# A change to a kernel

A Trainium2 kernel in Tile. Each change is traced through the code before it is run; then its result is given, and at the end why.

## The inputs

From the reference program:

~~~python
D_MODEL = 1024
BATCH = 1
SEQ = 512
DEPTH = 2
CTX_LEN = 256
GRID_W = 64
N_MIXERS = 3
N_MOD = 9
MACARON_WEIGHT = 0.5
D_FF = 256 * ((8 * D_MODEL // 3 + 255) // 256)
NORM_EPS = 1e-6
ROPE_THETA = 10000.0
Q_BLOCK = 128
DA_HEAD_DIM = 64
DA_HEADS = D_MODEL // (2 * DA_HEAD_DIM)
DA_WIDTH = DA_HEADS * 2 * DA_HEAD_DIM
HG_KEY = 128
HG_VAL = 128
HG_HEADS = D_MODEL // HG_VAL
HG_KW = HG_HEADS * HG_KEY
HG_VW = HG_HEADS * HG_VAL
HG_CHUNK = 64
GQA_HEAD_DIM = 128
GQA_Q_HEADS = D_MODEL // GQA_HEAD_DIM
GQA_KV_HEADS = GQA_Q_HEADS // 4
GQA_GROUP = GQA_Q_HEADS // GQA_KV_HEADS
GQA_Q_W = GQA_Q_HEADS * GQA_HEAD_DIM
GQA_KV_W = GQA_KV_HEADS * GQA_HEAD_DIM
N_DA = (DEPTH + N_MIXERS - 1) // N_MIXERS
N_HG = (DEPTH + N_MIXERS - 2) // N_MIXERS
N_GQA = (DEPTH + N_MIXERS - 3) // N_MIXERS
kernel_name = "hybrid_interleaved_dit_block"
_drawn_inputs = setup_inputs
def setup_inputs(seed: int = 0) -> dict:
    key = jax.random.key(seed)
    ks = jax.random.split(key, 24)
    def nrm(k, shape, scale):
        return scale * jax.random.normal(k, shape, jnp.float32)
    def gain(k, shape):
        return 1.0 + 0.02 * jax.random.normal(k, shape, jnp.float32)
    return {
        "x": nrm(ks[0], (BATCH, SEQ, D_MODEL), 1.0),
        "c": nrm(ks[1], (BATCH, D_MODEL), 1.0),
        "ctx": nrm(ks[2], (BATCH, CTX_LEN, D_MODEL), 1.0),
        "c_ctx": nrm(ks[3], (D_MODEL,), 1.0),
        "w_mod": nrm(ks[4], (DEPTH, D_MODEL, N_MOD * D_MODEL), 0.5 * D_MODEL ** -0.5),
        "b_mod": nrm(ks[5], (DEPTH, N_MOD * D_MODEL), 0.01),
        "norm_g": gain(ks[6], (DEPTH, 6, D_MODEL)),
        "ffn_w_in": nrm(ks[7], (DEPTH, 2, D_MODEL, 2 * D_FF), D_MODEL ** -0.5),
        "ffn_w_out": nrm(ks[8], (DEPTH, 2, D_FF, D_MODEL), D_FF ** -0.5),
        "da_w_qkv": nrm(ks[9], (N_DA, D_MODEL, 3 * DA_WIDTH), D_MODEL ** -0.5),
        "da_lambda": nrm(ks[10], (N_DA, 4, DA_HEAD_DIM), 0.1),
        "da_subln": gain(ks[11], (N_DA, 2 * DA_HEAD_DIM)),
        "da_w_o": nrm(ks[12], (N_DA, DA_WIDTH, D_MODEL), DA_WIDTH ** -0.5),
        "hg_w_in": nrm(ks[13], (N_HG, D_MODEL, 3 * HG_KW + 2 * HG_VW), D_MODEL ** -0.5),
        "hg_lower_bound": nrm(ks[14], (2, DEPTH, HG_KW), 0.5),
        "hg_norm": gain(ks[15], (N_HG, HG_VAL)),
        "hg_w_o": nrm(ks[16], (N_HG, HG_VW, D_MODEL), HG_VW ** -0.5),
        "gqa_w_qkv": nrm(ks[17], (N_GQA, D_MODEL, GQA_Q_W + 2 * GQA_KV_W), D_MODEL ** -0.5),
        "gqa_q_norm": gain(ks[18], (N_GQA, GQA_HEAD_DIM)),
        "gqa_k_norm": gain(ks[19], (N_GQA, GQA_HEAD_DIM)),
        "gqa_w_o": nrm(ks[20], (N_GQA, GQA_Q_W, D_MODEL), GQA_Q_W ** -0.5),
    }
def setup_inputs(seed=0):
    import zlib
    import numpy as np
    out = dict(_drawn_inputs(seed))
    spreads = {}
    factors = {'norm_g': 3.425, 'da_subln': 7.79, 'hg_lower_bound': 5.276, 'hg_norm': 8.0}
    for name, (base, spread) in spreads.items():
        noise = np.random.default_rng([zlib.crc32(name.encode()), seed]).standard_normal(out[name].shape)
        drawn = base * np.exp(spread * noise) if base else spread * noise
        out[name] = jnp.asarray(drawn.astype(out[name].dtype))
    for name, factor in factors.items():
        out[name] = (out[name] * factor).astype(out[name].dtype)
    return out
~~~

## The kernel

This version passes the check below. Parts that the changes do not touch are left out, as marked.

~~~python
import bisect
import math
from contextlib import ExitStack
import concourse.bass as bass
import concourse.tile as tile
from concourse import mybir
from concourse._compat import with_exitstack
F32 = mybir.dt.float32
F32R = mybir.dt.float32r
U32 = mybir.dt.uint32
AF = mybir.ActivationFunctionType
ALU = mybir.AluOpType
AX = mybir.AxisListType
PSUM = bass.MemoryType.PSUM
DRAM = bass.MemoryType.DRAM
P = 128
D = 1024
KC = D // P
NLAT = 512
NCTX = 256
NTOK = NLAT + NCTX
LT = NLAT // P
CT = NCTX // P
NT = LT + CT
DFF = 2816
FC = DFF // P
EPS = 1e-6
HEADS = 8
NPAIR = HEADS // 2
LAM_INIT = 0.8 - 0.6 * math.exp(-0.3 * 0)
GROUPS = [(0, 1), (1, 3), (4, 3), (7, 3), (10, 3), (13, 3), (16, 3), (19, 3)]
# ... lines 32 to 57 left out
):
    nc = tc.nc
    ctx.enter_context(tc.manual_schedule())
    def pool(name, bufs=1, space=None, side=None):
        kw = {}
        if space is not None:
            kw["space"] = space
        if side is not None:
            kw["side"] = side
        return tc.tile_pool(name=name, bufs=bufs, reuse_waits="tile", **kw)
    dram = ctx.enter_context(tc.tile_pool(name="dram", bufs=1, space=DRAM))
# ... lines 69 to 71 left out
    sm = ctx.enter_context(pool("sm", 4))
    cur = {}
    def tmp(shape, dtype=F32):
        return cur["tmp"].tile(shape, dtype, tag="tmp", name="tmp")
# ... lines 76 to 78 left out
    def ps_mm(shape):
        return mmp.tile(shape, F32, tag="mm", name="mm")
    def ps_tp(shape):
        return tpp.tile(shape, F32, tag="tp", name="tp")
    def ps_gv(shape):
        return gvp.tile(shape, F32, tag="gv", name="gv")
    x_d = dram.tile([NT, P, D], F32, name="x_d")
    gg_d = [dram.tile([2, D], F32, name=f"gg_d{i}") for i in range(6)]
    on_d = [[dram.tile([P, NTOK], F32, name=f"on_d{l}_{h}") for h in range(HEADS)] for l in range(2)]
    st_d = {
        (p, w): dram.tile([2, 2, 4, 32, NTOK], F32, name=f"st_d{p}{w}") for p in range(NPAIR) for w in "qk"
    }
    ident = per.tile([P, P], F32, name="ident")
    ones = per.tile([P, 1], F32, name="ones")
    epsc = per.tile([P, 1], F32, name="epsc")
    halfc = per.tile([P, 1], F32, name="halfc")
    cs = per.tile([P, KC, 32], F32, name="cs")
    bm = per.tile([P, 2, 9, KC], F32, name="bm")
    ng = per.tile([P, 2, 6, KC], F32, name="ng")
    modF = per.tile([P, 2, 9, KC, 2], F32, name="modF")
    Af = per.tile([P, 6, KC, 2], F32, name="Af")
    GGf = per.tile([P, 6, 2, KC], F32, name="GGf")
    craw = sm.tile([P, KC, 2], F32, name="craw", bufs=1)
# ... lines 102 to 107 left out
    class Jobs:
        def __init__(self):
            self.jobs = []
            self.pos = {}
            self.loaded = 0
            self.done = 0
            self.raws = {}
            self.res = {}
            self.limit = 0
            self.load_limit = 1 << 30
            self.gates = {}
            self.open = {True}
            self.units = []
        def add(self, key, src, shape, use, gate=None, unit=False):
            self.pos[key] = len(self.jobs)
            if gate is not None:
                self.gates[len(self.jobs)] = gate
            if unit:
                self.units.append(len(self.jobs))
            self.jobs.append((key, src, shape, use))
        def load_to(self, n):
            while self.loaded < min(n, len(self.jobs), self.load_limit):
                key, src, shape, _ = self.jobs[self.loaded]
                r = rawp.tile(shape, F32, tag="raw", name="raw")
                nc.sync.dma_start(out=r, in_=src)
                self.raws[self.loaded] = r
                self.loaded += 1
        def upto(self, n):
            n = min(n, self.limit, len(self.jobs))
            while self.done < n and self.gates.get(self.done, True) in self.open:
                self.load_to(self.done + 1)
                key, _, _, use = self.jobs[self.done]
                self.res[key] = use(self.raws.pop(self.done))
                self.done += 1
                self.load_to(self.done + 3)
        def look(self, key, ahead):
            j = bisect.bisect_right(self.units, self.pos[key]) + ahead - 1
            self.upto(self.units[min(j, len(self.units) - 1)] + 1)
        def need(self, key, ahead=0):
            self.upto(self.pos[key] + 1)
            if ahead:
                self.look(key, ahead)
            return self.res.pop(key)
    J = Jobs()
    def split(dst_hi, dst_lo, src):
        nc.scalar.copy(out=dst_hi, in_=src)
        nc.vector.tensor_tensor(out=dst_lo, in0=src, in1=dst_hi.bitcast(F32), op=ALU.subtract)
    def conv_unit(raw):
        n = raw.shape
        hl = hlp.tile([P, 2] + list(n[1:]), F32R, tag="hl", name="hl")
        split(hl[:, 0], hl[:, 1], raw)
        return hl
    def conv_wo(raw):
        hl = cur["wo"].tile([P, 2, D], F32R, tag="wo", name="wo")
        split(hl[:, 0], hl[:, 1], raw)
        return hl
    def conv_on(l, h):
        def use(raw):
            n = NTOK if l == 0 else NLAT
            o = cur["oT"][:, h] if h < 6 else cur["fp"].tile([P, 2, NTOK], F32R, tag="a", name="oa", bufs=3)
            split(o[:, 0, :n], o[:, 1, :n], raw)
            return o
        return use
    class Mods:
        def __init__(self):
            self.steps = iter(())
            self.left = 0
            self.pend = []
            self.loaded = []
        def start(self, parts, rings):
            self.parts = list(parts)
            self.todo = [(l, part, k) for (l, part) in parts for k in range(KC)]
            self.rings = rings
            self.ri = 0
            self.loaded = []
            self.left = len(parts) * (KC + 3)
            self.steps = self.run()
            for _ in rings:
                self.load()
        def load(self):
            if self.todo:
                l, part, k = self.todo.pop(0)
                pl, tag = self.rings[self.ri % len(self.rings)]
                self.ri += 1
                r = pl.tile([P, D], F32, tag=tag, name="mw", bufs={"mr": 2, "a": 3, "wo": 3}[tag])
                nc.sync.dma_start(out=r, in_=w_mod[l, k * P:(k + 1) * P, part * D:(part + 1) * D])
                self.loaded.append(r)
        def run(self):
            for (l, part) in self.parts:
# ... lines 197 to 232 left out
                if kind == 2:
                    nc.tensor.transpose(g[0:16, 0:128], GGf[:, si].rearrange("p m c -> p (m c)"), ident)
                    gt = sm.tile([16, P], F32, tag="gt", name="gt", bufs=1)
                    nc.vector.tensor_copy(gt, g[0:16, 0:128])
                    nc.gpsimd.dma_start(out=gg_d[si].rearrange("m (c p) -> (m c) p", p=P), in_=gt)
                yield
        def step(self, n=1):
            for _ in range(n):
                if self.left:
                    next(self.steps, None)
                    self.left -= 1
        def pace(self, slots):
            self.step(-(-self.left // max(slots, 1)))
    M = Mods()
    def load_gg(si):
        g = []
        for m in range(2):
            g.append(cur["mr"].tile([P, D], F32, tag="mr", name="gg"))
            nc.gpsimd.dma_start(out=g[m], in_=gg_d[si][m:m + 1, :].to_broadcast([P, D]))
        return g
    def rstd_of(src, n=1024.0):
        junk = tmp([P, D])
        ms = sm.tile([P, 1], F32, tag="ms", name="ms")
        nc.scalar.activation(out=junk, in_=src, func=AF.Square, scale=1.0 / math.sqrt(n), accum_out=ms)
        r = sm.tile([P, 1], F32, tag="rs", name="rs")
        nc.gpsimd.tensor_tensor(out=r, in0=ms, in1=epsc, op=ALU.add)
        nc.gpsimd.tensor_tensor(out=r, in0=r, in1=halfc, op=ALU.pow)
        return r
    class Ticker:
        def __init__(self):
            self.gen = None
            self.acc = 0.0
            self.every = 1.0
        def __call__(self, cost):
            self.acc += cost
            while self.acc >= self.every:
                self.acc -= self.every
                if self.gen is not None:
                    next(self.gen, None)
        def finish(self):
            if self.gen is not None:
                for _ in self.gen:
                    pass
            self.gen = None
    class Events:
        def __init__(self, events):
            self.events = sorted(events, key=lambda e: e[0])
            self.n = 0
        def __call__(self, cost=None):
            self.n += 1
            while self.events and (cost is None or self.events[0][0] <= self.n):
                self.events.pop(0)[1]()
    class Boundary:
        def __init__(self, si, y, xt, gg, nxt, nt, last=False, spill=False):
            self.si, self.y, self.xt, self.gg, self.nxt, self.nt = si, y, xt, gg, nxt, nt
            self.last, self.spill = last, spill
            self.r = {}
            self.r2 = {}
            self.hT = None
            self.units = 0
            self.rest = {}
        def stage_a(self, t):
            self.r[t] = rstd_of(self.y[:, t])
        def stage_b(self, t):
            y = self.y
            nc.vector.scalar_tensor_tensor(
                out=y[:, t], in0=y[:, t], scalar=self.r[t], in1=self.gg[0 if t < LT else 1], op0=ALU.mult, op1=ALU.mult)
            eng = nc.vector if t == self.nt - 1 else nc.gpsimd
            eng.tensor_tensor(out=self.xt[:, t], in0=self.xt[:, t], in1=y[:, t], op=ALU.add)
        def stage_n(self, t):
            xt = self.xt
            if self.last:
                nc.sync.dma_start(out=out[t * P:(t + 1) * P, :], in_=xt[:, t])
                return
            self.r2[t] = rstd_of(xt[:, t])
            if self.spill:
                nc.scalar.dma_start(out=x_d[t], in_=xt[:, t])
        def stage_c(self, t):
            if not self.last:
                nc.scalar.activation(out=self.y[:, t], in_=self.xt[:, t], func=AF.Copy, scale=self.r2[t])
# ... lines 313 to 367 left out
        def stream(self, mm):
            self.advance(2)
            self.flush(-1)
            for j in range(2 * self.nt):
                self.advance(j + 3)
                mm(j // 4, (2 * (j % 4), 2 * (j % 4) + 1))
                self.flush(j)
        def flush(self, j):
            for f, t in self.rest.get(j, ()):
                f(t)
    def new_hT():
        return per.tile([P, KC, 2, NTOK], F32R, tag="hT", name="hT")
    PASSES = ((0, 0), (0, 1), (1, 0))
    def mm_k(ps_ap, w, mv, k, nk=KC):
        for i, (a, b) in enumerate(PASSES):
            nc.tensor.matmul(
                out=ps_ap, lhsT=w[a], rhs=mv[b],
                start=(k == 0 and i == 0), stop=(k == nk - 1 and i == 2))
    def proj(w, hT, pt, a, b, tick=None):
        for k in range(KC):
            mm_k(pt, (w[:, 0, k], w[:, 1, k]), (hT[:, k, 0, a:b], hT[:, k, 1, a:b]), k)
            if tick:
                tick(3 * (b - a) / 2400.0)
    limits = {}
    def unit_src(ap, k=KC):
        return ap.rearrange("p (k f) -> p k f", k=k)
    def add_ffn(l, i):
        for c in range(FC):
            for gu in range(2):
                J.add(("w", l, i, c, gu), unit_src(w_in[l, i, c, gu]), [P, KC, P], conv_unit, unit=True)
            J.add(("wo", l, i, c), w_out[l, i, c * P:(c + 1) * P, :], [P, D], conv_wo,
                  gate=(l, i, [c0 for c0, n in GROUPS if c0 <= c < c0 + n][0]))
        limits["ffn", l, i] = len(J.jobs) + 3
# ... lines 401 to 407 left out
    def add_o(l, tag, wsrc):
        for h in range(HEADS):
            if h == 6:
                limits[tag + "o"] = len(J.jobs)
            n = NTOK if l == 0 else NLAT
            J.add((tag + "on", h), on_d[l][h][:, :n], [P, n], conv_on(l, h))
            J.add((tag + "wo", h), wsrc[h * P:(h + 1) * P, :], [P, D], conv_unit if h < 6 else conv_wo, unit=h < 6)
# ... lines 415 to 428 left out
    add_ffn(1, 1)
    def out_tile(t, aT, wos, y, firstg, tick=None, small=False):
        n = len(aT)
        po = None if small else ps_mm([P, D])
# ... lines 433 to 452 left out
    def ffn(l, i, fp, xt, B0, nt, nxt, mods, last=False, spill=False):
# ... lines 454 to 459 left out
        slots = 2 * FC - 8
        J.open.add((l, i, 0))
        for gi, (c0, gn) in enumerate(GROUPS):
            aT = []
            wos = []
            for c in range(c0, c0 + gn):
# ... lines 466 to 471 left out
                    def part(w, ps, b, ks):
                        sl = slice(256 * b, 256 * b + 256)
                        for k in ks:
                            mm_k(ps[:, sl], (w[:, 0, k], w[:, 1, k]), (B0.hT[:, k, 0, sl], B0.hT[:, k, 1, sl]), k)
                    late = []
                    def mm(b, ks):
                        part(wg, pg, b, ks)
                        if late:
                            part(wu, pu, *late.pop())
                        late.append((b, ks))
                        if b == 1 and ks[0] == 0 and mods:
                            M.start(mods, [(cur["mr"], "mr")] * 2)
                        if b == nt // 2 - 1 and ks[0] == 4:
                            J.look(("w", l, i, c, 1), 1)
# ... lines 486 to 515 left out
                a = fp.tile([P, 2, NTOK], F32R, tag="a", name="a", bufs=3)
# ... lines 517 to 524 left out
        B = Boundary(si, y, xt, gg, nxt, nt, last, spill)
        B.tail(lambda t, T: out_tile(t, aT, wos, y, False, T))
        return B
    def open_ffn(st, i):
        cur["tmp"] = st.enter_context(pool(f"tmp{i}", 3))
        cur["mr"] = st.enter_context(pool(f"mr{i}", 2))
        cur["wo"] = st.enter_context(pool(f"wo{i}", 3))
        cur["fp"] = st.enter_context(pool(f"ffn{i}"))
        return cur["fp"]
    def y_tile():
        return cur["y"].tile([P, NT, D], F32, tag="y", name="y")
    with ExitStack() as st:
# ... lines 537 to 539 left out
        xt = fp.tile([P, NT, D], F32, tag="x", name="xt")
        B0 = Boundary(None, y0, xt, None, 0, NT)
        def load_x(t):
            src = x[t * P:(t + 1) * P, :] if t < LT else xc[(t - LT) * P:(t - LT + 1) * P, :]
            nc.sync.dma_start(out=xt[:, t], in_=src)
# ... lines 545 to 558 left out
        N_, C_ = B0.stage_n, B0.stage_c
        B0.rest = {2: [(N_, 4), (N_, 5)], 3: [(C_, 4), (C_, 5)]}
        B = ffn(0, 0, fp, xt, B0, NT, 1, [(0, q) for q in range(2, 8)], spill=True)
        first = (ps_mm([P, D]), ps_mm([P, D]))
        wu = [J.need(("dqk", 0, 0, ab)) for ab in range(2)]
        def part(ab, b, ks):
            sl = slice(256 * b, 256 * b + 256)
            for k in ks:
                mm_k(first[ab][:, sl], (wu[ab][:, 0, k], wu[ab][:, 1, k]), (B.hT[:, k, 0, sl], B.hT[:, k, 1, sl]), k)
        late = []
        def mm_first(b, ks):
            part(0, b, ks)
            if late:
                part(1, *late.pop())
            late.append((b, ks))
# ... lines 574 to 576 left out
    def o_groups(tag, groups, ykey, nt, tick):
        y = cur[ykey]
        for gi, hs in enumerate(groups):
            aT = []
            wos = []
            for h in hs:
                aT.append(J.need((tag + "on", h)))
                tick(1.0)
                wos.append(J.need((tag + "wo", h)))
                tick(1.0)
            for t in range(nt):
                out_tile(t, aT, wos, y, gi == 0, tick, True)
    lamN = per.tile([P, 1], F32, name="lamN")
    sub8 = per.tile([P, 1], F32, name="sub8")
    lbv = per.tile([P, 2, HEADS], F32, name="lbv")
    oml = per.tile([P, 2, HEADS], F32, name="oml")
    hgn = per.tile([P, 1], F32, name="hgn")
    y_st = ExitStack()
    with ExitStack() as st:
        dp = st.enter_context(pool("da"))
        pst = ExitStack()
        pp = pst.enter_context(pool("dproj"))
        J.limit = limits["da"]
        J.load_limit = limits["do"]
        CSt = pp.tile([P, 2, NLAT], F32, name="CSt")
        nc.sync.dma_start(out=CSt, in_=rope_cs)
        lp = pp.tile([P, 4, 64], F32, tag="rt", name="lp", bufs=3)
        nc.sync.dma_start(out=lp, in_=da_lam.to_broadcast([P, 256]).rearrange("p (a b) -> p a b", a=4))
        nc.sync.dma_start(out=sub8, in_=da_sub)
        nc.sync.dma_start(out=hgn, in_=hg_ng)
        lb = pp.tile([P, 2, 2, HEADS], F32, tag="rt", name="lb", bufs=3)
        nc.sync.dma_start(out=lb, in_=hg_lb)
        lq = sm.tile([P, 2, 64], F32, tag="gt", name="lq", bufs=1)
        lv = lp.rearrange("p (a two) b -> p a two b", two=2)
        nc.vector.tensor_tensor(out=lq, in0=lv[:, :, 0], in1=lv[:, :, 1], op=ALU.mult)
        ls = sm.tile([P, 2], F32, tag="ls", name="ls", bufs=1)
        nc.vector.reduce_sum(out=ls, in_=lq, axis=AX.X)
        le = sm.tile([P, 2], F32, tag="le", name="le", bufs=1)
# ... lines 615 to 618 left out
        lm = sm.tile([P, 2, HEADS], F32, tag="lm", name="lm", bufs=1)
# ... lines 620 to 624 left out
        nc.vector.reciprocal(out=lm, in_=lm)
        for dd in range(2):
            nc.vector.tensor_tensor(out=lb[:, :, dd], in0=lb[:, :, dd], in1=lm, op=ALU.mult)
        nc.vector.tensor_tensor(out=lbv, in0=lb[:, :, 0], in1=lb[:, :, 1], op=ALU.add)
        nc.vector.tensor_tensor(out=lbv, in0=lbv, in1=lb[:, :, 0], op=ALU.subtract)
        nc.vector.tensor_scalar(out=oml, in0=lbv, scalar1=-1.0, scalar2=1.0, op0=ALU.mult, op1=ALU.add)
        stk = {}
        def load_stack(p, j):
            kst = dp.tile([P, NTOK], F32R, tag="kst", name="kst", bufs=3)
            qst = dp.tile([P, 2, NTOK], F32R, tag="qst", name="qst", bufs=3)
            nc.sync.dma_start(out=kst.bitcast(F32), in_=st_d[p, "k"][:, :, j].rearrange("v a i t -> (v a) i t"))
            for v in range(2):
                for dup in range(2):
                    nc.sync.dma_start(out=qst[64 * dup:64 * dup + 64, v].bitcast(F32), in_=st_d[p, "q"][v, :, j])
            stk[p, j] = (kst, qst)
        def attn(p, vh):
            items = [(hh, t) for hh in range(2) for t in range(NT)]
            state = {}
            aTs = {}
            def scores_softmax(hh, t):
                n = NTOK if t < LT else NCTX
                pts = []
                sums = sm.tile([P, 2], F32, tag="sums", name="sums")
                for m in range(2):
                    kst, qst = stk[p, 2 * hh + m]
                    sc = ps_mm([P, D])
                    for v in range(2):
                        lhs = qst[:, v, t * P:(t + 1) * P]
                        if t < LT:
                            nc.tensor.matmul(out=sc[:, 0:NLAT], lhsT=lhs, rhs=kst[:, 0:NLAT], start=(v == 0), stop=(v == 1))
                        nc.tensor.matmul(out=sc[:, n - NCTX:n], lhsT=lhs, rhs=kst[:, NLAT:NTOK], start=(v == 0), stop=(v == 1))
                    mx = sm.tile([P, 1], F32, tag="mx", name="mx")
                    nc.vector.reduce_max(out=mx, in_=sc[:, :n], axis=AX.X)
                    nm = sm.tile([P, 1], F32, tag="nm", name="nm")
                    nc.vector.tensor_scalar(out=nm, in0=mx, scalar1=-0.125, scalar2=None, op0=ALU.mult)
                    pt = dp.tile([P, NTOK], F32, tag="pt", name="pt", bufs=4)
                    nc.scalar.activation(out=pt[:, :n], in_=sc[:, :n], func=AF.Exp, scale=0.125, bias=nm,
                                         accum_out=sums[:, m:m + 1])
                    pts.append(pt)
                state[hh, t] = (pts, sums, n)
            def combine(hh, t):
                pts, sums, n = state[hh, t]
                rc = sm.tile([P, 2], F32, tag="rc", name="rc")
                nc.vector.reciprocal(out=rc, in_=sums)
                c1 = sm.tile([P, 1], F32, tag="c1", name="c1")
                nc.vector.tensor_tensor(out=c1, in0=rc[:, 1:2], in1=lamN, op=ALU.mult)
                nc.vector.tensor_scalar(out=pts[0][:, :n], in0=pts[0][:, :n], scalar1=rc[:, 0:1], scalar2=None, op0=ALU.mult)
                nc.vector.scalar_tensor_tensor(
                    out=pts[0][:, :n], in0=pts[1][:, :n], scalar=c1, in1=pts[0][:, :n], op0=ALU.mult, op1=ALU.add)
            def transp(hh, t):
                pts, _, n = state.pop((hh, t))
                nk = n // P
                if t % 2 == 0:
                    aTs[hh, t // 2] = dp.tile([P, NT, 2, 256], F32R, tag="aT", name="aT", bufs=2)
                aT = aTs[hh, t // 2]
                c = (t % 2) * P
                step = 3 if nk == NT else 2
                for k0 in range(0, nk, step):
                    tp = ps_tp([P, step, P])
                    for kk in range(step):
                        nc.tensor.transpose(tp[:, kk], pts[0][:, (k0 + kk) * P:(k0 + kk + 1) * P], ident)
                    split(aT[:, k0:k0 + step, 0, c:c + P], aT[:, k0:k0 + step, 1, c:c + P], tp)
            ofs = {}
            def av(hh, b):
                aT = aTs.pop((hh, b))
                ot = ps_gv([P, 512])
                ks = list(range(NT)) if b < 2 else [LT, LT + 1]
                for n_, kk in enumerate(ks):
                    for i_, (u, v) in enumerate(PASSES):
                        nc.tensor.matmul(
                            out=ot[:, 0:256], lhsT=vh[hh][:, kk, u], rhs=aT[:, n_, v],
                            start=(n_ == 0 and i_ == 0), stop=(n_ == len(ks) - 1 and i_ == 2))
                if b == 0:
                    ofs[hh] = dp.tile([P, NTOK], F32, tag="of", name="of", bufs=2)
                nc.scalar.copy(out=ofs[hh][:, b * 256:b * 256 + 256], in_=ot[:, 0:256])
            def finish(hh):
                of = ofs.pop(hh)
                r = sm.tile([P, NT], F32, tag="r2", name="r2", bufs=2)
                for (j0, j1) in ((0, LT), (LT, NT)):
                    sq = dp.tile([P, NLAT], F32, tag="sq", name="sq", bufs=1)
                    nc.scalar.activation(out=sq[:, 0:(j1 - j0) * P], in_=of[:, j0 * P:j1 * P], func=AF.Square)
                    yield
                    ot = ps_gv([P, 512])
                    for j in range(j1 - j0):
                        nc.tensor.matmul(out=ot[:, j:j + 1], lhsT=sq[:, j * P:(j + 1) * P], rhs=ones, start=True, stop=True)
                    nc.vector.tensor_scalar(out=r[:, j0:j1], in0=ot[:, 0:j1 - j0], scalar1=1.0 / P, scalar2=EPS,
                                            op0=ALU.mult, op1=ALU.add)
                nc.gpsimd.tensor_tensor(out=r, in0=r, in1=halfc.to_broadcast([P, NT]), op=ALU.pow)
                yield
                for (j0, j1) in ((0, LT), (LT, NT)):
                    ot = ps_gv([P, 512])
                    for j in range(j0, j1):
                        nc.tensor.matmul(out=ot[:, (j - j0) * P:(j - j0 + 1) * P], lhsT=r[:, j:j + 1].to_broadcast([P, P]),
                                         rhs=ident, start=True, stop=True)
                    nc.vector.scalar_tensor_tensor(
                        out=of[:, j0 * P:j1 * P], in0=of[:, j0 * P:j1 * P], scalar=sub8, in1=ot[:, 0:(j1 - j0) * P],
                        op0=ALU.mult, op1=ALU.mult)
                    yield
                nc.sync.dma_start(out=on_d[0][2 * p + hh], in_=of)
# ... lines 724 to 726 left out
            def work():
                if fin and next(fin[0], 1) == 1:
                    fin.pop(0)
            for idx in range(n + 2):
                if 1 <= idx <= n:
                    combine(*items[idx - 1])
                if idx >= 2:
                    h1, t1 = items[idx - 2]
                    transp(h1, t1)
                if idx < n:
                    hh, t = items[idx]
                    scores_softmax(hh, t)
                    if t == NT - 1 and hh == 0:
                        load_stack(p, 3)
                yield
                if avs:
                    h2, b2 = avs.pop()
                    av(h2, b2)
                    if b2 == 2:
                        fin.append(finish(h2))
                else:
                    work()
                if idx >= 2 and t1 % 2 == 1:
                    avs.append((h1, t1 // 2))
                yield
            h2, b2 = avs.pop()
            av(h2, b2)
            fin.append(finish(h2))
# ... lines 755 to 757 left out
        T = Ticker()
        for p in range(NPAIR):
            T.every = 47.0 / 33
            for wi, w in enumerate("qk"):
                ab_t = pp.tile([P, 2, NTOK], F32, tag="ab", name="ab_t")
                for ab in range(2):
                    if p == 0 and wi == 0:
                        nc.scalar.copy(out=ab_t[:, ab], in_=first[ab][:, 0:NTOK])
                        continue
                    u = J.need(("dqk", p, wi, ab), 2)
                    for (a0, a1) in ((0, NLAT), (NLAT, NTOK)):
                        pl = ps_tp([P, 512])
                        proj(u, hT, pl[:, 0:a1 - a0], a0, a1, T)
                        nc.scalar.copy(out=ab_t[:, ab, a0:a1], in_=pl[:, 0:a1 - a0])
                hl = pp.tile([P, 2, 2, NTOK], F32R, tag="qkhl", name="qkhl")
                for ab in range(2):
                    t1 = pp.tile([P, NLAT], F32, tag="rt", name="t1", bufs=3)
                    t2 = pp.tile([P, NLAT], F32, tag="rt", name="t2", bufs=3)
                    nc.gpsimd.tensor_tensor(out=t2, in0=ab_t[:, 1, 0:NLAT], in1=CSt[:, 1 - ab], op=ALU.mult)
                    nc.vector.tensor_tensor(out=t1, in0=ab_t[:, 0, 0:NLAT], in1=CSt[:, ab], op=ALU.mult)
                    nc.vector.tensor_tensor(out=t1, in0=t1, in1=t2, op=ALU.subtract if ab == 0 else ALU.add)
                    split(hl[:, 0, ab, 0:NLAT], hl[:, 1, ab, 0:NLAT], t1)
                split(hl[:, 0, :, NLAT:], hl[:, 1, :, NLAT:], ab_t[:, :, NLAT:])
                for v in range(2):
                    for ab in range(2):
                        nc.sync.dma_start(out=st_d[p, w][v, ab].rearrange("j i t -> (j i) t"),
                                            in_=hl[:, v, ab].bitcast(F32))
            vh = [dp.tile([P, NT, 2, P], F32R, tag="vh", name="vh", bufs=3) for _ in range(2)]
            wv = [J.need(("dv", p, 0), 1), J.need(("dv", p, 1), 1)]
            for t2_ in range(NT // 2):
# ... lines 788 to 796 left out
                for hh in range(2):
                    sl = slice(2 * t2_, 2 * t2_ + 2)
                    split(vh[hh][:, sl, 0], vh[hh][:, sl, 1], pv[:, :, hh * P:(hh + 1) * P])
            T.finish()
            for j in range(3):
                load_stack(p, j)
# ... lines 803 to 809 left out
        T.every = 50.0 / 34
        o_groups("d", [(0, 1, 2), (3, 4, 5)], "yo", NT, T)
        T.finish()
    def mixer_tail(l, tag, si, nt, nxt, fp, xp):
        for t in range(nt):
            nc.gpsimd.dma_start(out=xp[:, t], in_=x_d[t])
        gg = load_gg(si)
        J.load_limit = 1 << 30
        J.limit = limits[("da", "hg")[l] + "o2"]
        aT = [J.need((tag + "on", h)) for h in (6, 7)]
        wos = [J.need((tag + "wo", h)) for h in (6, 7)]
        B = Boundary(si, cur["yo"], xp, gg, nxt, nt)
        J.upto(J.limit)
        B.tail(lambda t, T: out_tile(t, aT, wos, cur["yo"], False, T))
        return B
    with ExitStack() as st:
        fp = open_ffn(st, 1)
        xp = fp.tile([P, NT, D], F32, tag="x", name="xp")
        B = mixer_tail(0, "d", 1, NT, 2, fp, xp)
        J.limit = limits["ffn", 0, 1]
        B = ffn(0, 1, fp, xp, B, NT, 3, [(0, 8)] + [(1, q) for q in range(0, 3)])
        J.limit = limits["ffn", 1, 0]
        B = ffn(1, 0, fp, xp, B, NT, 4, [(1, q) for q in range(3, 9)], spill=True)
        vfirst = (ps_mm([P, 4, 256]), ps_mm([P, 4, 256]))
        wv = [J.need(("hi", 0, 0)), J.need(("hi", 0, 1))]
        def part(j, b, ks):
            t = 2 * b + j
            for k in ks:
                mm_k(vfirst[j][:, b], (B.hT[:, k, 0, t * P:(t + 1) * P], B.hT[:, k, 1, t * P:(t + 1) * P]),
                     (wv[k // 4][:, 0, k % 4], wv[k // 4][:, 1, k % 4]), k)
# ... lines 840 to 844 left out
    with ExitStack() as st:
# ... lines 846 to 848 left out
        mk = hp.tile([P, 7, P], U32, name="mk")
        nc.sync.dma_start(out=mk, in_=lmask)
        def blk(ap, L):
            return ap.rearrange("p (n two l) -> p n two l", two=2, l=L)
        def scan(h, F, Kt, qv, gs, v2):
            hh = h % 2
            Qt = hp.tile([P, 2, NLAT], F32, tag="Qt", name="Qt", bufs=1)
            kd = hp.tile([P, NLAT], F32, tag="kd", name="kd", bufs=1)
# ... lines 857 to 859 left out
            att = hp.tile([P, NT, NLAT], F32, tag="att", name="att", bufs=1)
            diag = att.rearrange("p s t -> p (s t)")[:, 0:LT * (NLAT + P)].rearrange("p (i w) -> p i w", i=LT)[:, :, 0:P]
            packs = {}
            def pack(lev):
                L = 1 << (lev - 1)
                Kp = hp.tile([P, NLAT], F32, tag="Kp", name="Kp", bufs=2)
                Qp = hp.tile([P, NLAT], F32, tag="Qp", name="Qp", bufs=2)
                for d in range(2):
                    nc.scalar.copy(out=blk(Kp, L)[:, :, d], in_=blk(Kt[:, d, 0:NLAT], L)[:, :, d])
                    nc.scalar.copy(out=blk(Qp, L)[:, :, 1 - d], in_=blk(Qt[:, d], L)[:, :, 1 - d])
                packs[lev] = (Kp, Qp)
# ... lines 871 to 877 left out
            T = F
            for lev in range(1, 11):
                L = 1 << (lev - 1)
# ... lines 881 to 909 left out
                if lev < 10:
# ... lines 911 to 922 left out
                    if lev <= 8:
                        nb = NTOK // (2 * L)
                        Tn = hp.tile([P, 2, nb], F32, tag=f"T{lev % 2}", name="Tn", bufs=1)
                        Tv = T.rearrange("p d (n two) -> p d n two", two=2)
                        nc.vector.tensor_tensor(out=Tn, in0=Tv[:, :, :, 0], in1=Tv[:, :, :, 1], op=ALU.mult)
                        T = Tn
# ... lines 929 to 935 left out
            of = hp.tile([P, NLAT], F32, tag="of", name="of", bufs=1)
            nc.scalar.copy(out=of, in_=ot)
            sq = hp.tile([P, NLAT], F32, tag="sq", name="sq", bufs=1)
# ... lines 939 to 943 left out
            r = sm.tile([P, LT], F32, tag="r4", name="r4")
# ... lines 945 to 955 left out
        T = Ticker()
        v2 = None
        for h in range(HEADS):
            T.every = (33.0 + (15 if h % 2 == 0 else 0)) / 16
            if h % 2 == 0:
                v2n = hp.tile([P, NT, 256], F32, tag="v2", name="v2", bufs=2)
# ... lines 962 to 977 left out
            F = hp.tile([P, 2, NTOK], F32, tag="F", name="F", bufs=2)
            Kt = hp.tile([P, 2, NTOK], F32, tag="Kt", name="Kt", bufs=2)
            qv = hp.tile([P, NLAT], F32, tag="qv", name="qv", bufs=2)
            gs = hp.tile([P, NLAT], F32, tag="gs", name="gs", bufs=2)
# ... lines 982 to 1006 left out
        T.every = 2.0
        o_groups("h", [(0, 1, 2), (3, 4, 5)], "yo", LT, T)
        T.finish()
    with ExitStack() as st:
        fp = open_ffn(st, 2)
        xp = fp.tile([P, NT, D], F32, tag="x", name="xp")
        B = mixer_tail(1, "h", 4, LT, 5, fp, xp)
        J.limit = limits["ffn", 1, 1]
        ffn(1, 1, fp, xp, B, LT, None, [], last=True)
    y_st.close()
def _layout(inputs):
# ... lines 1018 to 1045 left out
    col = np.tile(np.arange(64, dtype=np.float32), NLAT // 64)
    ang = np.concatenate([r[:, None] * inv, col[:, None] * inv], axis=-1).astype(np.float32)
    co = np.tile(np.cos(ang.astype(np.float64)).astype(np.float32).T, (4, 1))
    si = np.tile(np.sin(ang.astype(np.float64)).astype(np.float32).T, (4, 1))
# ... lines 1050 to 1055 left out
        axis=1)
    return {k: np.ascontiguousarray(v) for k, v in a.items()}
_INS = ["x", "xc", "cT", "w_mod", "bmT", "ngT", "w_in", "w_out", "da_qk", "da_v", "da_lam", "da_sub", "da_wo",
        "hg_w", "hg_i", "hg_lb", "hg_ng", "hg_wo", "rope_cs", "eye", "lmask"]
def kernel(**inputs):
# ... lines 1061 to 1068 left out
    for name in _INS:
        arr = lay[name]
        arrays[f"in_{name}_dram"] = arr
        args.append(nc.dram_tensor(f"in_{name}_dram", arr.shape, _mybir.dt.from_np(arr.dtype), kind="ExternalInput").ap())
    o = nc.dram_tensor("out_0_dram", (NLAT, D), _mybir.dt.from_np(_np.dtype("float32")), kind="ExternalOutput").ap()
# ... lines 1074 to 1078 left out
~~~

## The check

Each version is built for the chip and then run in the instruction-level simulator with its race detector on. The run must end, and the outputs must be finite and agree with the reference within bounds. A version can fail by a data race, a semaphore race, a deadlock, NaN or inf, wrong values, a read of memory that it has not written, or a refusal by the build. The simulator fills memory that was never written with NaN and refuses most reads of bytes that still belong to an earlier tile. Tile gives a tile its slot at its first write; tiles of one tag take their slots in the order in which the code first writes them, while other ready work may be reordered; a deadlock over slots is found when the kernel is built.

## Change 1, to the kernel above

~~~diff
--- before.py
+++ after.py
@@ -263,13 +263,22 @@
             self.gen = None
             self.acc = 0.0
             self.every = 1.0
+            self.now = 0.0
+            self.due = []
+        def later(self, delay, fn):
+            self.due.append((self.now + delay, fn))
         def __call__(self, cost):
+            self.now += cost
+            while self.due and self.due[0][0] <= self.now:
+                self.due.pop(0)[1]()
             self.acc += cost
             while self.acc >= self.every:
                 self.acc -= self.every
                 if self.gen is not None:
                     next(self.gen, None)
         def finish(self):
+            while self.due:
+                self.due.pop(0)[1]()
             if self.gen is not None:
                 for _ in self.gen:
                     pass
@@ -600,11 +609,11 @@
         J.load_limit = limits["do"]
         CSt = pp.tile([P, 2, NLAT], F32, name="CSt")
         nc.sync.dma_start(out=CSt, in_=rope_cs)
-        lp = pp.tile([P, 4, 64], F32, tag="rt", name="lp", bufs=3)
+        lp = pp.tile([P, 4, 64], F32, tag="rt", name="lp", bufs=2)
         nc.sync.dma_start(out=lp, in_=da_lam.to_broadcast([P, 256]).rearrange("p (a b) -> p a b", a=4))
         nc.sync.dma_start(out=sub8, in_=da_sub)
         nc.sync.dma_start(out=hgn, in_=hg_ng)
-        lb = pp.tile([P, 2, 2, HEADS], F32, tag="rt", name="lb", bufs=3)
+        lb = pp.tile([P, 2, 2, HEADS], F32, tag="rt", name="lb", bufs=2)
         nc.sync.dma_start(out=lb, in_=hg_lb)
         lq = sm.tile([P, 2, 64], F32, tag="gt", name="lq", bufs=1)
         lv = lp.rearrange("p (a two) b -> p a two b", two=2)
@@ -629,46 +638,60 @@
         nc.vector.tensor_tensor(out=lbv, in0=lbv, in1=lb[:, :, 0], op=ALU.subtract)
         nc.vector.tensor_scalar(out=oml, in0=lbv, scalar1=-1.0, scalar2=1.0, op0=ALU.mult, op1=ALU.add)
         stk = {}
-        def load_stack(p, j):
-            kst = dp.tile([P, NTOK], F32R, tag="kst", name="kst", bufs=3)
-            qst = dp.tile([P, 2, NTOK], F32R, tag="qst", name="qst", bufs=3)
-            nc.sync.dma_start(out=kst.bitcast(F32), in_=st_d[p, "k"][:, :, j].rearrange("v a i t -> (v a) i t"))
+        def load_stack(p, hh):
+            st_ = dp.tile([P, 5, NTOK], F32R, tag="stk", name="stk", bufs=2)
+            q, k = st_d[p, "q"], st_d[p, "k"]
+            def ld(p0, n, c, src):
+                nc.sync.dma_start(out=st_[p0:p0 + n, c].bitcast(F32), in_=src)
+            j = 2 * hh
+            ld(0, 128, 0, q[:, :, j].rearrange("v a i t -> (v a) i t"))
+            for m in range(2):
+                for dup in range(2):
+                    ld(64 * dup, 64, 2 + m, k[0, :, j + m])
+                ld(64 * m, 64, 4, k[1, :, j + m])
             for v in range(2):
-                for dup in range(2):
-                    nc.sync.dma_start(out=qst[64 * dup:64 * dup + 64, v].bitcast(F32), in_=st_d[p, "q"][v, :, j])
-            stk[p, j] = (kst, qst)
+                ld(64 - 64 * v, 64, 1, q[v, :, j + 1])
+            stk[p, hh] = st_
         def attn(p, vh):
             items = [(hh, t) for hh in range(2) for t in range(NT)]
             state = {}
             aTs = {}
-            def scores_softmax(hh, t):
+            s0s = {}
+            def scores_softmax(hh, t, between):
                 n = NTOK if t < LT else NCTX
+                st_ = stk[p, hh]
+                if t == 0:
+                    s0s[hh] = sm.tile([P, NT], F32, tag="s0", name="s0", bufs=3)
+                s1 = sm.tile([P, 1], F32, tag="s1", name="s1")
+                nms, scs = [], []
+                for m in range(2):
+                    sc = ps_mm([P, D])
+                    r0 = 64 * m
+                    for i in range(2):
+                        lhs = st_[:, m, t * P:(t + 1) * P] if i == 0 else st_[r0:r0 + 64, m, t * P:(t + 1) * P]
+                        rhs = st_[:, 2 + m] if i == 0 else st_[r0:r0 + 64, 4]
+                        if t < LT:
+                            nc.tensor.matmul(out=sc[:, 0:NLAT], lhsT=lhs, rhs=rhs[:, 0:NLAT], start=(i == 0), stop=(i == 1))
+                        nc.tensor.matmul(out=sc[:, n - NCTX:n], lhsT=lhs, rhs=rhs[:, NLAT:NTOK], start=(i == 0), stop=(i == 1))
+                    nm = sm.tile([P, 1], F32, tag="nm", name="nm")
+                    nc.vector.tensor_reduce(out=nm, in_=sc[:, :n], axis=AX.X, op=ALU.max, negate=True)
+                    nms.append(nm)
+                    scs.append(sc)
+                lo = between()
                 pts = []
-                sums = sm.tile([P, 2], F32, tag="sums", name="sums")
                 for m in range(2):
-                    kst, qst = stk[p, 2 * hh + m]
-                    sc = ps_mm([P, D])
-                    for v in range(2):
-                        lhs = qst[:, v, t * P:(t + 1) * P]
-                        if t < LT:
-                            nc.tensor.matmul(out=sc[:, 0:NLAT], lhsT=lhs, rhs=kst[:, 0:NLAT], start=(v == 0), stop=(v == 1))
-                        nc.tensor.matmul(out=sc[:, n - NCTX:n], lhsT=lhs, rhs=kst[:, NLAT:NTOK], start=(v == 0), stop=(v == 1))
-                    mx = sm.tile([P, 1], F32, tag="mx", name="mx")
-                    nc.vector.reduce_max(out=mx, in_=sc[:, :n], axis=AX.X)
-                    nm = sm.tile([P, 1], F32, tag="nm", name="nm")
-                    nc.vector.tensor_scalar(out=nm, in0=mx, scalar1=-0.125, scalar2=None, op0=ALU.mult)
                     pt = dp.tile([P, NTOK], F32, tag="pt", name="pt", bufs=4)
-                    nc.scalar.activation(out=pt[:, :n], in_=sc[:, :n], func=AF.Exp, scale=0.125, bias=nm,
-                                         accum_out=sums[:, m:m + 1])
+                    nc.scalar.activation(out=pt[:, :n], in_=scs[m][:, :n], func=AF.Exp, bias=nms[m],
+                                         accum_out=s0s[hh][:, t:t + 1] if m == 0 else s1)
                     pts.append(pt)
-                state[hh, t] = (pts, sums, n)
+                lo()
+                state[hh, t] = (pts, s1, n)
             def combine(hh, t):
-                pts, sums, n = state[hh, t]
-                rc = sm.tile([P, 2], F32, tag="rc", name="rc")
-                nc.vector.reciprocal(out=rc, in_=sums)
+                pts, s1, n = state[hh, t]
+                rc = sm.tile([P, 1], F32, tag="rc", name="rc")
+                nc.vector.reciprocal(out=rc, in_=s1)
                 c1 = sm.tile([P, 1], F32, tag="c1", name="c1")
-                nc.vector.tensor_tensor(out=c1, in0=rc[:, 1:2], in1=lamN, op=ALU.mult)
-                nc.vector.tensor_scalar(out=pts[0][:, :n], in0=pts[0][:, :n], scalar1=rc[:, 0:1], scalar2=None, op0=ALU.mult)
+                nc.vector.scalar_tensor_tensor(out=c1, in0=rc, scalar=s0s[hh][:, t:t + 1], in1=lamN, op0=ALU.mult, op1=ALU.mult)
                 nc.vector.scalar_tensor_tensor(
                     out=pts[0][:, :n], in0=pts[1][:, :n], scalar=c1, in1=pts[0][:, :n], op0=ALU.mult, op1=ALU.add)
             def transp(hh, t):
@@ -679,11 +702,18 @@
                 aT = aTs[hh, t // 2]
                 c = (t % 2) * P
                 step = 3 if nk == NT else 2
+                parts = []
                 for k0 in range(0, nk, step):
                     tp = ps_tp([P, step, P])
                     for kk in range(step):
                         nc.tensor.transpose(tp[:, kk], pts[0][:, (k0 + kk) * P:(k0 + kk + 1) * P], ident)
-                    split(aT[:, k0:k0 + step, 0, c:c + P], aT[:, k0:k0 + step, 1, c:c + P], tp)
+                    hi = aT[:, k0:k0 + step, 0, c:c + P]
+                    nc.scalar.copy(out=hi, in_=tp)
+                    parts.append((aT[:, k0:k0 + step, 1, c:c + P], tp, hi.bitcast(F32)))
+                def lo():
+                    for o, i0, i1 in parts:
+                        nc.vector.tensor_tensor(out=o, in0=i0, in1=i1, op=ALU.subtract)
+                return lo
             ofs = {}
             def av(hh, b):
                 aT = aTs.pop((hh, b))
@@ -699,16 +729,19 @@
                 nc.scalar.copy(out=ofs[hh][:, b * 256:b * 256 + 256], in_=ot[:, 0:256])
             def finish(hh):
                 of = ofs.pop(hh)
+                s0 = s0s.pop(hh)
                 r = sm.tile([P, NT], F32, tag="r2", name="r2", bufs=2)
-                for (j0, j1) in ((0, LT), (LT, NT)):
-                    sq = dp.tile([P, NLAT], F32, tag="sq", name="sq", bufs=1)
-                    nc.scalar.activation(out=sq[:, 0:(j1 - j0) * P], in_=of[:, j0 * P:j1 * P], func=AF.Square)
+                e = sm.tile([P, NT], F32, tag="e2", name="e2", bufs=2)
+                nc.vector.scalar_tensor_tensor(out=e, in0=s0, scalar=EPS, in1=s0, op0=ALU.mult, op1=ALU.mult)
+                for (j0, j1) in ((0, 2), (2, 4), (4, 6)):
+                    sq = dp.tile([P, 256], F32, tag="sq", name="sq", bufs=1)
+                    nc.scalar.activation(out=sq, in_=of[:, j0 * P:j1 * P], func=AF.Square)
                     yield
                     ot = ps_gv([P, 512])
                     for j in range(j1 - j0):
                         nc.tensor.matmul(out=ot[:, j:j + 1], lhsT=sq[:, j * P:(j + 1) * P], rhs=ones, start=True, stop=True)
-                    nc.vector.tensor_scalar(out=r[:, j0:j1], in0=ot[:, 0:j1 - j0], scalar1=1.0 / P, scalar2=EPS,
-                                            op0=ALU.mult, op1=ALU.add)
+                    nc.vector.scalar_tensor_tensor(out=r[:, j0:j1], in0=ot[:, 0:j1 - j0], scalar=1.0 / P, in1=e[:, j0:j1],
+                                                   op0=ALU.mult, op1=ALU.add)
                 nc.gpsimd.tensor_tensor(out=r, in0=r, in1=halfc.to_broadcast([P, NT]), op=ALU.pow)
                 yield
                 for (j0, j1) in ((0, LT), (LT, NT)):
@@ -727,18 +760,18 @@
             def work():
                 if fin and next(fin[0], 1) == 1:
                     fin.pop(0)
-            for idx in range(n + 2):
-                if 1 <= idx <= n:
-                    combine(*items[idx - 1])
-                if idx >= 2:
-                    h1, t1 = items[idx - 2]
-                    transp(h1, t1)
+            load_stack(p, 1)
+            for idx in range(n + 1):
+                h1, t1 = items[idx - 1]
+                def between():
+                    return transp(h1, t1) if idx else (lambda: None)
                 if idx < n:
-                    hh, t = items[idx]
-                    scores_softmax(hh, t)
-                    if t == NT - 1 and hh == 0:
-                        load_stack(p, 3)
+                    scores_softmax(*items[idx], between)
+                else:
+                    between()()
                 yield
+                if idx < n:
+                    combine(*items[idx])
                 if avs:
                     h2, b2 = avs.pop()
                     av(h2, b2)
@@ -746,7 +779,7 @@
                         fin.append(finish(h2))
                 else:
                     work()
-                if idx >= 2 and t1 % 2 == 1:
+                if idx and t1 % 2 == 1:
                     avs.append((h1, t1 // 2))
                 yield
             h2, b2 = avs.pop()
@@ -757,31 +790,48 @@
                 work()
         T = Ticker()
         for p in range(NPAIR):
-            T.every = 47.0 / 33
+            T.every = 47.0 / 32
             for wi, w in enumerate("qk"):
-                ab_t = pp.tile([P, 2, NTOK], F32, tag="ab", name="ab_t")
+                ab_t = None
+                qs = 0.125 if w == "q" else 1.0
                 for ab in range(2):
                     if p == 0 and wi == 0:
-                        nc.scalar.copy(out=ab_t[:, ab], in_=first[ab][:, 0:NTOK])
+                        if ab_t is None:
+                            ab_t = pp.tile([P, 2, NTOK], F32, tag="ab", name="ab_t")
+                        nc.scalar.activation(out=ab_t[:, ab], in_=first[ab][:, 0:NTOK], func=AF.Copy, scale=qs)
                         continue
                     u = J.need(("dqk", p, wi, ab), 2)
                     for (a0, a1) in ((0, NLAT), (NLAT, NTOK)):
                         pl = ps_tp([P, 512])
                         proj(u, hT, pl[:, 0:a1 - a0], a0, a1, T)
-                        nc.scalar.copy(out=ab_t[:, ab, a0:a1], in_=pl[:, 0:a1 - a0])
+                        if ab_t is None:
+                            ab_t = pp.tile([P, 2, NTOK], F32, tag="ab", name="ab_t")
+                        nc.scalar.activation(out=ab_t[:, ab, a0:a1], in_=pl[:, 0:a1 - a0], func=AF.Copy, scale=qs)
                 hl = pp.tile([P, 2, 2, NTOK], F32R, tag="qkhl", name="qkhl")
-                for ab in range(2):
-                    t1 = pp.tile([P, NLAT], F32, tag="rt", name="t1", bufs=3)
-                    t2 = pp.tile([P, NLAT], F32, tag="rt", name="t2", bufs=3)
+                def rotated(ab, t1, hl=hl):
+                    split(hl[:, 0, ab, 0:NLAT], hl[:, 1, ab, 0:NLAT], t1)
+                def stored(ab_t=ab_t, hl=hl, w=w, p=p):
+                    split(hl[:, 0, :, NLAT:], hl[:, 1, :, NLAT:], ab_t[:, :, NLAT:])
+                    nc.sync.dma_start(out=st_d[p, w].rearrange("v a j i t -> (j i) (v a) t"),
+                                      in_=hl.rearrange("p v a t -> p (v a) t").bitcast(F32))
+                    if w == "k":
+                        load_stack(p, 0)
+                def rotate(ab, ab_t=ab_t):
+                    t1 = pp.tile([P, NLAT], F32, tag="rt", name="t1", bufs=2)
+                    t2 = pp.tile([P, NLAT], F32, tag="rt", name="t2", bufs=2)
+                    nc.gpsimd.tensor_tensor(out=t1, in0=ab_t[:, 0, 0:NLAT], in1=CSt[:, ab], op=ALU.mult)
                     nc.gpsimd.tensor_tensor(out=t2, in0=ab_t[:, 1, 0:NLAT], in1=CSt[:, 1 - ab], op=ALU.mult)
-                    nc.vector.tensor_tensor(out=t1, in0=ab_t[:, 0, 0:NLAT], in1=CSt[:, ab], op=ALU.mult)
-                    nc.vector.tensor_tensor(out=t1, in0=t1, in1=t2, op=ALU.subtract if ab == 0 else ALU.add)
-                    split(hl[:, 0, ab, 0:NLAT], hl[:, 1, ab, 0:NLAT], t1)
-                split(hl[:, 0, :, NLAT:], hl[:, 1, :, NLAT:], ab_t[:, :, NLAT:])
-                for v in range(2):
-                    for ab in range(2):
-                        nc.sync.dma_start(out=st_d[p, w][v, ab].rearrange("j i t -> (j i) t"),
-                                            in_=hl[:, v, ab].bitcast(F32))
+                    nc.gpsimd.tensor_tensor(out=t1, in0=t1, in1=t2, op=ALU.subtract if ab == 0 else ALU.add)
+                    return t1
+                def first_half(t1, hl=hl, rotate=rotate, rotated=rotated):
+                    rotated(0, t1, hl)
+                    t1 = rotate(1)
+                    def second_half(hl=hl, rotated=rotated, stored=stored):
+                        rotated(1, t1, hl)
+                        stored()
+                    T.later(3.0, second_half)
+                t1 = rotate(0)
+                T.later(2.5, lambda t1=t1, f=first_half: f(t1))
             vh = [dp.tile([P, NT, 2, P], F32R, tag="vh", name="vh", bufs=3) for _ in range(2)]
             wv = [J.need(("dv", p, 0), 1), J.need(("dv", p, 1), 1)]
             for t2_ in range(NT // 2):
@@ -798,8 +848,6 @@
                     sl = slice(2 * t2_, 2 * t2_ + 2)
                     split(vh[hh][:, sl, 0], vh[hh][:, sl, 1], pv[:, :, hh * P:(hh + 1) * P])
             T.finish()
-            for j in range(3):
-                load_stack(p, j)
             T.gen = attn(p, vh)
         pst.close()
         cur["y"] = y_st.enter_context(pool("y1", 1, side="right"))
~~~

### Trace

1. Hunks in the diff's order.
   - `Ticker` gains `now`, `due` and `later`; `finish` drains `due` before the generator.
   - Tag `rt` goes from 3 slots to 2.
   - `load_stack(p, hh)`: tags `kst`/`qst` (3 slots each) become `stk`, [P,5,768], 2 slots.
   - `scores_softmax`: both `sc` tiles (tag `mm`) are alive at once; the max is negated; `between` runs before the exps; new tags are `s0`, `s1`.
   - `combine`: softmax is left unnormalised by s0.
   - `transp`: the low half is deferred to `lo()`, so two `tp` tiles stay open.
   - `finish(hh)`: eps becomes EPS·s0², and `sq` is 256 wide.
   - attn loop: one stage shorter.
   - Projection: q is scaled by 0.125, the second rotation, the splits and the store are deferred through `T.later`, and `ab_t` is created just before its first write.
   - The `load_stack` loop after `T.finish()` is removed.

2. Scores. For m=0, channel 0 holds q_hi in rows 0-63 and q_lo in 64-127, and channel 2 holds k_hi twice, so pass i=0 gives (q_hi+q_lo)·k_hi. Pass i=1 uses rows 0-63: q_hi against `ld(64 * m, 64, 4, k[1, :, j + m])`, which is k_lo. For m=1, `ld(64 - 64 * v, 64, 1, ...)` puts q_hi in rows 64-127, where r0=64 reads it against k_lo. All five channels are written on all 128 partitions. Only lo·lo is lost, as in `PASSES`.

3. Does a 64-row matmul collide in PSUM with a different row tile? The Trainium skill warns about two different row tiles in one bank. Each `sc` has its own banks, and each bank gets one half-array tile besides the full-array one, whose rows overlap it. The hazardous pair of disjoint tiles in one bank does not occur.

4. Scaling. q carries 0.125, so exp(sc − max) equals the old exponent. Unnormalised, the row is s0 times the old one: c1 = rc·s0·lamN. The later RMS is taken with `scalar=EPS, in1=s0`, giving EPS·s0², so the scale cancels exactly. `s0s[hh]` is created at t=0, and columns 0..5 are written before `finish` starts. The arithmetic holds.

5. `stk` slots. Can `load_stack(p,0)` come while pair p−1 still reads its first half? Projection cost per q or k `ab` is 8·3·768/2400 = 7.68, so k's rotation starts at 30.72 and its store is later. By 30.72 about 30.72·32/47 ≈ 20 generator steps have run. Each idx takes two yields, and idx 5, the last hh=0 score, is step 11. Those readers are already in the code. `load_stack(p,1)` starts with `attn(p)`, after `T.finish()` drained pair p−1. No overlap there.

6. `aT` (2 slots): the b0 tile opens at idx 1 and `av` reads it at idx 3; b1 opens at idx 3 and b2 at idx 5. `pt` (4 slots): `transp` of idx−1 reads before the next exps but one. Both fit. Two open `tp` tiles beside an open `pl`: the depth of `tpp` is in lines left out. The `lo` subtract on VectorE needs only ScalarE's earlier copy, so no wait cycle is shown.

7. Space: `stk` takes 30720 B against 27648 B before, `sq` gives back 1024 B and `rt` 2048 B. The net is zero.

8. `rt` with 2 slots: `rotate(0)` fills both, and `first_half` calls `rotated(0, t1, hl)` before `rotate(1)`. The lp/lb reads printed precede them. `stored` is late bound inside `first_half`, but q's `first_half` fires during k's projection, before `stored` is redefined at its end. Names resolve properly.

9. `ab`: the tag has no `bufs`, and `pp` is `pool("dproj")` with bufs=1, hence one slot. Take p=0. q's tile is filled from `first`; `rotate(0)` runs at now=0 and due is 2.5. k's first projection, width 512, ticks 3·512/2400 = 0.64 per k. Values: 0.64, 1.28, 1.92, 2.56. At 2.56 `first_half` fires and sets `T.later(3.0, second_half)`, due 5.56. The remaining ticks end at 8·0.64 = 5.12.

10. At 5.12 `proj` returns, and `if ab_t is None` creates k's tile, first written by `nc.scalar.activation(out=ab_t[:, ab, a0:a1], ...)`. q's tile still has an unissued reader: `stored`, with `split(hl[:, 0, :, NLAT:], hl[:, 1, :, NLAT:], ab_t[:, :, NLAT:])`. Width-256 ticks are 0.32: 5.44, then 5.76, which fires it, after k's first write in the code.

11. Is it the same for later pairs? The times are relative to the end of q's projection, so p=1..3 also give 2.56, 5.56, 5.12. It is not marginal rounding.

12. Consequence: k's first write on ScalarE needs the only `ab` slot, freed when q's tile has its last read. That read includes a `nc.scalar.copy` placed behind it on ScalarE, whose queue the Trainium skill gives as strict FIFO. In written order ScalarE waits for itself. The old code had every q read before k's projection.

13. Could reordering save it? The late copy depends only on q's tile and `hl`, so a scheduler that hoists ready work could issue it first. The kernel enters `tc.manual_schedule()`, which points at the written order being kept; no printed line settles this.

14. Weighing: data, scaling, stack slots and space close. The one inversion is `ab`, present in every pair and met first at p=0. If the written order stands, a slot deadlock is expected at build; a pass would rest on the copy being hoisted. The forecast is a deadlock with moderate confidence.

Verdict before the run: it deadlocks (chance of passing: 37 in 100).

### Result

The version deadlocked.

~~~text
DeadlockException: Deadlock detected!
Tile ab_t_4801 (needed by I-4802, InstActivation from kernel.py::809) is waiting for a slot of tag 'ab' of pool 'dproj' (bufs=1); all of that tag's slots are held by ab_t_4750.
Tile tp_4865 (needed by I-4866, InstMatmult from kernel.py::392) is waiting for a slot of tag 'tp' (without tag= or offset=, a tile's tag is its name) of pool 'ps_tp' (bufs=3); all of that tag's slots are held by tp_4769, tp_4803, tp_4839.
If the tiles on a line above must be live at the same time, raise bufs= for their tag or give some of them another tag.
  line 1122, in kernel: with _tile.TileContext(nc) as tc:
~~~

## Trying a fix

Steps 10 and 12 found it: `ab_t_4801`, first written by `I-4802`, waits for the one `ab` slot of `ab_t_4750`; the `tp` line follows from that. The context split must precede the next projection; moving it out of `stored` needs no second slot.

~~~diff
--- before.py
+++ after.py
@@ -809,8 +809,8 @@
                         nc.scalar.activation(out=ab_t[:, ab, a0:a1], in_=pl[:, 0:a1 - a0], func=AF.Copy, scale=qs)
                 hl = pp.tile([P, 2, 2, NTOK], F32R, tag="qkhl", name="qkhl")
+                split(hl[:, 0, :, NLAT:], hl[:, 1, :, NLAT:], ab_t[:, :, NLAT:])
                 def rotated(ab, t1, hl=hl):
                     split(hl[:, 0, ab, 0:NLAT], hl[:, 1, ab, 0:NLAT], t1)
-                def stored(ab_t=ab_t, hl=hl, w=w, p=p):
-                    split(hl[:, 0, :, NLAT:], hl[:, 1, :, NLAT:], ab_t[:, :, NLAT:])
+                def stored(hl=hl, w=w, p=p):
                     nc.sync.dma_start(out=st_d[p, w].rearrange("v a j i t -> (j i) (v a) t"),
                                       in_=hl.rearrange("p v a t -> p (v a) t").bitcast(F32))
~~~

The last reads of q's `ab_t` now come from `rotate(1)` at 2.56, before k's first write at 5.12. The earlier first write of `hl` meets its single slot, but q's store is issued at 5.76 and k's `hl` begins at 15.36; `T.finish()` covers the next pair. Space is unchanged. The remaining risk is a fault hidden until now, such as two open `tp` tiles beside those of left-out lines. A pass is more likely than not. Chance of passing: 75 in 100.

The patched version passed the check.

The pass confirms that `ab` with one slot suffices once the context split is written before the next projection; the patched version was not run on a chip. That the split "must precede the next projection" asks too much: it has only to precede the next tile's first write at 5.12, as `rotate(1)` at 2.56 does. The patch cures the fault for the check by removing the inverted order, not by hiding it. It gives up only the deferral of that split. The second rotation, `rotate(1)`, the other splits and the store stay deferred; `rotate(0)` was written at once in change 1 too. The other hunks were tested only together.

## Why change 1 failed

A tag's next tile takes its slot at its first write. With one slot, every reader of the earlier tile has to be scheduled before that point. A reader written after it cannot be when it stands behind the waiting write, as the late `nc.scalar.copy` does on ScalarE. `pool` gives `bufs=1` by default, and `ab` names no other count. Before the change, the rotation and all splits followed each projection at once in the code, so no read of the old `ab_t` could fall behind the next one's first write.

On a chip. The build stops while the instructions are being ordered, so no program exists and nothing reaches a chip.

The trace in hindsight. The forecast was right, by the right cause. Steps 9, 10 and 12 decided it, and their numbers hold on a recount. The zero net of step 7 leaves out the small `sm` tags (`sums` and `mx` go, `s0`, `s1` and `e2` come). Step 13 left open whether the late copy could be hoisted; the build shows that it was not. Step 6 left the depth of `tpp` to lines left out; the message gives it as 3. The message does not name the pair; p=0 is likely, since its k projection is the first to reach this code. Scores, scaling and stack loads were not run in the failing version; they ran, and passed, in the patched version.

To carry over. When a change defers a tile's last reads by a cost counter, sum the ticks up to the first write that needs the tile's slot again, which with one slot is the next one of the tag. Check that the deferred reads are written before it, or at least do not wait behind it.
